# A change to a kernel

A Trainium2 kernel in raw Bass. Each change is traced through the code before it is run; then its result is given, and at the end why.

## The inputs

From the reference program:

~~~python
D_MODEL = 1024
BATCH = 1
SEQ = 256
DEPTH = 2
DEC_BATCH = 8
DEC_SEQ = 8
PAST_LEN = 2048
PAGE_SIZE = 128
N_META = 16
GDN_HEADS = 4
GDN_DK = 128
GDN_DV = 128
GDN_QK_W = GDN_HEADS * GDN_DK
GDN_V_W = GDN_HEADS * GDN_DV
GDN_CONV = 4
GDN_CONV_CH = 2 * GDN_QK_W + GDN_V_W
CHUNK = 64
SC_CH = D_MODEL - GDN_V_W
SC_CONV = 3
D_FF = 2816
NORM_EPS = 1e-6
L2_EPS = 1e-6
OFF_Q = 0
OFF_K = OFF_Q + GDN_QK_W
OFF_V = OFF_K + GDN_QK_W
OFF_Z = OFF_V + GDN_V_W
OFF_BETA = OFF_Z + GDN_V_W
OFF_A = OFF_BETA + GDN_HEADS
OFF_B = OFF_A + GDN_HEADS
OFF_C = OFF_B + SC_CH
OFF_H = OFF_C + SC_CH
PROJ_W = OFF_H + SC_CH
kernel_name = "hymba_gdn_shortconv_macaron_step"
_drawn_inputs = setup_inputs
def setup_inputs(seed: int = 0) -> dict:
    key = jax.random.key(seed)
    ks = jax.random.split(key, 20)
    nrm = jax.random.normal
    dt = jnp.exp(jax.random.uniform(ks[9], (DEPTH, GDN_HEADS), minval=math.log(1e-3), maxval=math.log(1e-1)))
    return {
        "x_prompt": nrm(ks[0], (BATCH, SEQ, D_MODEL), jnp.float32),
        "x_sample": nrm(ks[1], (DEC_BATCH, DEC_SEQ, D_MODEL), jnp.float32),
        "state_gdn": 0.1 * nrm(ks[2], (DEPTH, DEC_BATCH, GDN_HEADS, GDN_DK, GDN_DV), jnp.float32),
        "cache_gdn_conv": nrm(ks[3], (DEPTH, DEC_BATCH, GDN_CONV - 1, GDN_CONV_CH), jnp.float32),
        "cache_sconv": nrm(ks[4], (DEPTH, DEC_BATCH, SC_CONV - 1, SC_CH), jnp.float32),
        "meta_tokens": nrm(ks[5], (N_META, D_MODEL), jnp.float32),
        "w_in": nrm(ks[6], (DEPTH, D_MODEL, PROJ_W), jnp.float32) * D_MODEL ** -0.5,
        "w_out": nrm(ks[7], (DEPTH, D_MODEL, D_MODEL), jnp.float32) * D_MODEL ** -0.5,
        "conv_gdn": nrm(ks[8], (DEPTH, GDN_CONV, GDN_CONV_CH), jnp.float32) * GDN_CONV ** -0.5,
        "conv_sc": nrm(ks[10], (DEPTH, SC_CONV, SC_CH), jnp.float32) * SC_CONV ** -0.5,
        "a_log": jnp.log(jax.random.uniform(ks[11], (DEPTH, GDN_HEADS), minval=1.0, maxval=16.0)),
        "dt_bias": dt + jnp.log(-jnp.expm1(-dt)),
        "gdn_norm": 1.0 + 0.01 * nrm(ks[12], (DEPTH, GDN_DV), jnp.float32),
        "norm_gains": 1.0 + 0.01 * nrm(ks[13], (DEPTH, 6, D_MODEL), jnp.float32),
        "ffn1_gate": nrm(ks[14], (DEPTH, D_MODEL, D_FF), jnp.float32) * D_MODEL ** -0.5,
        "ffn1_up": nrm(ks[15], (DEPTH, D_MODEL, D_FF), jnp.float32) * D_MODEL ** -0.5,
        "ffn1_down": nrm(ks[16], (DEPTH, D_FF, D_MODEL), jnp.float32) * D_FF ** -0.5,
        "ffn2_gate": nrm(ks[17], (DEPTH, D_MODEL, D_FF), jnp.float32) * D_MODEL ** -0.5,
        "ffn2_up": nrm(ks[18], (DEPTH, D_MODEL, D_FF), jnp.float32) * D_MODEL ** -0.5,
        "ffn2_down": nrm(ks[19], (DEPTH, D_FF, D_MODEL), jnp.float32) * D_FF ** -0.5,
    }
def setup_inputs(seed=0):
    import zlib
    import numpy as np
    out = dict(_drawn_inputs(seed))
    spreads = {}
    factors = {}
    for name, (base, spread) in spreads.items():
        noise = np.random.default_rng([zlib.crc32(name.encode()), seed]).standard_normal(out[name].shape)
        drawn = base * np.exp(spread * noise) if base else spread * noise
        out[name] = jnp.asarray(drawn.astype(out[name].dtype))
    for name, factor in factors.items():
        out[name] = (out[name] * factor).astype(out[name].dtype)
    return out
~~~

## The kernel

This version passes the check below. Parts that the changes do not touch are left out, as marked.

~~~python
import itertools
from contextlib import ExitStack
import numpy as np
import concourse.bass as bass
from concourse import mybir
F32 = mybir.dt.float32
F32R = mybir.dt.float32r
ALU = mybir.AluOpType
ACT = mybir.ActivationFunctionType
P = 128
DEPTH = 2
D_MODEL = 1024
KT = D_MODEL // P
HEADS = 4
N_PROMPT, N_META = 256, 16
SEQS, SEQ_T = 8, 8
N_SAMPLE = SEQS * SEQ_T
T = N_PROMPT + N_SAMPLE + N_META
TT = 3
TP = TT * P
C_TILE = 2
META_AT = N_SAMPLE
D_FF = 2816
FT = D_FF // P
# ... lines 25 to 27 left out
EPS = 1e-6
# ... lines 29 to 47 left out
PR_IN = N_UP + N_DOWN
PR_OUT = PR_IN + 2 * N_IN
PRODUCTS = 2 * (N_UP + N_DOWN) + 2 * N_IN + 2 * N_OUT
# ... lines 51 to 57 stand in the diff
PART_KT = [(0, 3), (3, 6), (6, KT)]
# ... lines 59 to 65 stand in the diff
READ_AT, OUT_AT = 35, 49
TILES = [("qkv", n) for n in range(6)] + [("z", 0), ("qkv", 6), ("qkv", 7), ("z", 1), ("qkv", 8), ("z", 2), ("qkv", 9), ("z", 3),
                                         ("qkv", 10), ("qkv", 11)] + [("b", n) for n in range(4)]
# ... lines 69 to 81 left out
def delta_stages():
    after = {("kst",): [(("vt", C_TILE), LAG)]}
    for n, t in enumerate(ORDER):
        levels = LEVELS[t]
        after["vt", t] = []
        after["unit", t] = []
# ... lines 88 to 106 stand in the diff
        after["nv", t] = [(inverse, LAG), (read, LAG), (("vt", t), LAG)]
        after["o", t] = [(("nv", t), LAG), (("kt", t), LAG)]
        after["st", t] = [(("o", t), 0), (("kt", t), LAG)]
# ... lines 110 to 114 left out
    for half in range(2):
# ... lines 116 to 121 left out
    pairs = [(h, half) for half in range(2) for h in range(HEADS)]
    for k, (h, half) in enumerate(pairs):
# ... lines 124 to 133 left out
def mixer_steps():
# ... lines 135 to 137 left out
    slot_work = [[] for _ in range(end)]
# ... lines 139 to 146 left out
    slot_work[gates_at + 1] += [("gb", ORDER[1])]
    slot_work[gates_at + 2] += [("gb", ORDER[2]), ("table",)]
# ... lines 149 to 167 stand in the diff
        slot_work[scores_at + 2 * n + 1].append(("kk", t))
    for i in range(QKV_T + 4, tiles - 1):
# ... lines 170 to 172 left out
        at = (TILE_OF["z", n] + 1 - first) * PARTS
# ... lines 174 to 183 left out
    for n in range(READS):
        slot_work[READ_AT + n].append(("read", n))
    slot_work[OUT_AT].append(("oC",))
# ... lines 187 to 193 stand in the diff
            followers[other].append((name, lag))
    earliest = {("vt", t): silu_end + 3 for t in ORDER}
# ... lines 196 to 202 left out
    at = {}
# ... lines 204 to 238 left out
    for step in mixer_steps():
        if step[0] in EVACUATED_BY and step != ("o", C_TILE):
# ... lines 241 to 246 left out
    def __init__(self, sem, per_layer=0, by=1):
        self.sem, self.per, self.by = sem, per_layer, by
    def at(self, n, layer=0):
        return (layer * self.per + n + 1) * self.by
class Chain:
    def __init__(self, engine, sem):
        self.engine, self.sem, self.n = engine, sem, 0
    def step(self, ins):
        ins.then_inc(self.sem, 1)
        self.n += 1
        self.engine.wait_ge(self.sem, self.n)
def decoder_trunk(nc, io):
    ctx = ExitStack()
    with ctx:
        cursor = [(nc.sbuf_base + 63) // 64 * 64]
        def place(name, shape, dt, at):
            return nc.alloc_sbuf_tensor_at(name, shape, dt, offset=at)
        def region(nbytes):
            at = cursor[0]
            cursor[0] = (at + nbytes + 31) // 32 * 32
            return at
        def size(shape):
            return int(np.prod(shape[1:])) * 4
        def sb(name, shape, dt=F32):
            return place(name, shape, dt, region(size(shape)))
        def stack(at, *specs):
            out = []
            for name, shape, dt in specs:
                out.append(place(name, shape, dt, at))
                at += (size(shape) + 31) // 32 * 32
            return out, at
# ... lines 278 to 290 left out
        EPSC = sb("EPSC", [P, 2])
        HIST_G = sb("HIST_G", [P, DEPTH, QKV_T, SEQS, G_HIST])
# ... lines 293 to 308 stand in the diff
        ACCX = sb("ACCX", [P, TP])
        TMP = [sb(f"TMP{i}", [P, T]) for i in range(2)]
# ... lines 311 to 318 left out
        SSQ = sb("SSQ", [P, TT, 2 * HEADS])
        h_at = region(2 * FT * T * 4)
        (HH, HL), h_end = stack(h_at, ("HH", [P, FT, T], F32R), ("HL", [P, FT, T], F32R))
        (KTL, MI, _), e_end = stack(h_at, ("KTL", [P, TT, HEADS, P], F32), ("MI", [P, C_TILE, HEADS, P], F32),
                                    ("VSPARE", [P, HEADS, P], F32))
        (EXT,), at = stack(e_end - size([P, 2 * HEADS, G_LEN]), ("EXT", [P, QKV_T, G_LEN], F32))
        (OH, _, OL), _ = stack(at, ("OH", [P, HEADS, TP], F32R), ("OV", [P, HEADS, TP], F32),
                                  ("OL", [P, HEADS, TP], F32R))
        (QKV, UEXT, ZS, BY, QKM), at = stack(
            at, ("QKV", [P, QKV_T, TP], F32), ("UEXT", [P, 4, S_LEN], F32), ("ZS", [P, HEADS, T], F32),
# ... lines 329 to 341 stand in the diff
        SQ8 = place("SQ8", [P, KT, T], F32, at - size([P, KT, T]))
        g_at = region(8 * T * 4)
# ... lines 344 to 346 left out
        (VS, CV0, CV1, RB2), at = stack(g_at, ("VS", [P, TT, HEADS, P], F32), ("CV0", [P, G_LEN], F32),
                                   ("CV1", [P, G_LEN], F32), ("RB2", [P, T], F32))
# ... lines 349 to 354 left out
        (DA, EGB, KST), at = stack(y_at, ("DA", [P, TT, HEADS, P], F32), ("EGB", [P, HEADS, P], F32),
                                   ("KST", [P, HEADS, P], F32))
# ... lines 357 to 362 left out
        XB = {0: XM0[:, :, :], 1: XM1[:, :, :], 2: EGB[:, :, :]}
        NVP = DA
        PS = ctx.enter_context(nc.psum_tensor("PS", [P, 8, 512], F32))
        GROUP_ORDER, LEFT_PSUM, N_EVAC = delta_groups()
        GROUP_INDEX = {name: n for n, name in enumerate(GROUP_ORDER)}
        def sig(name, per, by=1):
            return Signal(ctx.enter_context(nc.semaphore(name)), per, by)
        def sem(name):
            return ctx.enter_context(nc.semaphore(name))
# ... lines 372 to 386 left out
        gate_scaled, up_scaled, silu_done, h_full, h_hi, h_lo = (
            sig(n, 2 * FT) for n in ("gate_scaled", "up_scaled", "silu_done", "h_full", "h_hi", "h_lo"))
        hist_set = sig("hist_set", 1)
# ... lines 390 to 396 stand in the diff
        seq_read, seq_keys, seq_out = sig("seq_read", 1), sig("seq_keys", 1), sig("seq_out", 1)
        new_hist, qk_hist = sig("new_hist", 2), sig("qk_hist", 1)
        key_norm, seq_copied = sig("key_norm", 1), sig("seq_copied", 1)
        small = sig("small", 1 + TT)
        to_act, to_dve = sig("to_act", 3 + TT), sig("to_dve", 1 + TT)
# ... lines 402 to 408 stand in the diff
        kst_zero = sig("kst_zero", 1)
        seq_spread = sig("seq_spread", 2 * HEADS)
# ... lines 411 to 416 left out
        def mask(name, width=P):
            return MK[:, MASKS.index(name), 0:width]
# ... lines 419 to 428 left out
        def heads_bank(name):
            return PS[:, 5 + GROUP_INDEX[name] % 3, :].rearrange("p (h n) -> p h n", h=HEADS)
# ... lines 431 to 443 stand in the diff
        P16 = PS[:, 4, 0:48].rearrange("p (t c) -> p t c", t=TT)
        CUM = PS[:, 5 + GROUP_INDEX["cum",] % 3, :]
# ... lines 446 to 452 stand in the diff
        (BETA, G, GC, EG, NEG_EG, KTS, EL, NK, CK, WQ, RO, T0, T1, T2, T3, T4) = (TOK[:, i, :, :] for i in range(16))
        def qT(cols):
# ... lines 455 to 459 left out
        def tcols(t):
            return slice(t * P, (t + 1) * P)
# ... lines 462 to 472 left out
        STEPS = mixer_steps()
# ... lines 474 to 476 left out
        NTH = {step: sum(other[0] == step[0] for other in STEPS[:n]) for n, step in enumerate(STEPS)}
        SEQ_NAMES = [name for name in GROUP_ORDER if name[0] == "sn"]
        SEQ_BUF = [SB0, SB1]
        def quad(n):
# ... lines 481 to 487 stand in the diff
            return (layer * CHUNKS + c) % SLOTS
        def loads_before(layer, c, half):
# ... lines 490 to 507 left out
        def silu_of(kind, n, layer):
            return act_out.at(SILUS.index((kind, n)), layer)
# ... lines 510 to 514 left out
        def _(sp):
# ... lines 516 to 523 left out
            def load_half(layer, c, half):
                slot, cols = slot_of(layer, c), piece(c, half)
# ... lines 526 to 578 left out
        def _(pool):
# ... lines 580 to 585 left out
            for layer in range(DEPTH):
# ... lines 587 to 599 left out
                for step in STEPS:
                    what, t = step[0], step[-1]
                    if what == "evac" and TILES[t][0] == "qkv":
# ... lines 603 to 605 left out
                        ins = pool.tensor_copy(NEW_G[:, n, 1:, :], seqs(EXT[:, n, G_SEQ0:])[:, :, SEQ_T:])
                        if n == 2 * HEADS - 1:
# ... lines 608 to 617 stand in the diff
                            pool.wait_ge(new_hist.sem, new_hist.at(0, layer))
                            pool.dma_start(io["new_g"][layer], NEW_G[:, :, :, :]).then_inc(hist_out.sem, 16)
# ... lines 620 to 635 left out
        def _(act):
            ch = Chain(act, chain_act)
            def split_high(layer, c, half):
                if layer == DEPTH:
                    return
                slot, cols = slot_of(layer, c), piece(c, half)
                act.wait_ge(*landed(layer, c, half))
                act.activation(WH[slot][:, cols], RAW[slot][:, cols], ACT.Copy).then_inc(split_hi.sem, 1)
# ... lines 644 to 724 left out
                        act.wait_ge(act_out.sem, silu_of("qkv", n - 4, layer))
# ... lines 726 to 731 left out
                    act.wait_ge(act_out.sem, silu_of("qkv", QKV_T - 4 + n, layer))
# ... lines 733 to 746 left out
            def evacuated(ins):
                ins.then_inc(evac["act"].sem, 1)
            def group(name, layer):
                act.wait_ge(filled.sem, filled.at(GROUP_INDEX[name], layer))
                return heads_bank(name)
# ... lines 752 to 756 left out
            def mixer(layer):
                act.preload_act_table(ACT.Exp)
                for step in STEPS:
# ... lines 760 to 766 left out
                    elif what == "sq":
                        act.wait_ge(act_out.sem, silu_of("qkv", t, layer))
                        if t >= 2:
                            act.wait_ge(sq_summed.sem, sq_summed.at(t - 2, layer))
                        act.activation(SQX[t % 2][:, :], QKV[:, t, :], ACT.Square).then_inc(qk_sq.sem, 1)
# ... lines 772 to 782 left out
                    elif what == "cum":
                        act.wait_ge(filled.sem, filled.at(GROUP_INDEX[step], layer))
# ... lines 785 to 789 left out
                    elif what == "key_norms":
                        act.wait_ge(to_act.sem, to_act.at(2, layer))
                        act.activation(NK, SSQ[:, :, HEADS:], ACT.Sqrt).then_inc(key_norm.sem, 1)
                    elif what == "gb":
                        act.wait_ge(dd_raw.sem, dd_raw.at(NTH[step], layer))
                        act.activation(DA[:, t, :, :], DA[:, t, :, :], ACT.Exp).then_inc(dd_exp.sem, 1)
                        evacuated(act.activation(QKM[:, t, :, :], heads_bank(step), ACT.Exp))
                    elif what == "vt":
                        act.wait_ge(key_norm.sem, key_norm.at(0, layer))
# ... lines 799 to 818 stand in the diff
                        if t == 0:
                            act.wait_ge(filled.sem, filled.at(GROUP_INDEX["y", C_TILE, LEVELS[C_TILE][-1]], layer))
                        else:
                            act.wait_ge(filled.sem, filled.at(GROUP_INDEX["kst",], layer))
# ... lines 823 to 826 left out
                    elif what == "key_twin":
                        act.wait_ge(key_lo.sem, key_lo.at(NTH["key_lo", t], layer))
                        one, two = KEY_LO[t]
                        act.activation(KSP[t][quad(two), :, :], KSP[t][quad(one), :, :].bitcast(F32),
                                       ACT.Copy).then_inc(key_twin.sem, 1)
# ... lines 832 to 836 left out
                    elif what == "val_twin":
                        act.wait_ge(val_lo.sem, val_lo.at(NTH["val_lo", t], layer))
                        one, two = VAL_LO[t]
                        act.activation(VSP[t][quad(two), :, :], VSP[t][quad(one), :, :].bitcast(F32),
                                       ACT.Copy).then_inc(val_twin.sem, 1)
                    elif what == "read" and t == READS - 1:
                        act.wait_ge(seq_read.sem, seq_read.at(0, layer))
                        act.wait_ge(kst_zero.sem, kst_zero.at(0, layer))
                        act.activation(KST[:, :, 0:N_SAMPLE], READ_QK[:, :, 1, :], ACT.Copy).then_inc(seq_keys.sem, 1)
                    elif what == "o" and t == C_TILE:
                        act.wait_ge(seq_out.sem, seq_out.at(0, layer))
                        act.activation(kT(tcols(t)), SEQ_READ, ACT.Copy)
                        act.activation(vT(tcols(t)), SEQ_READ, ACT.Square).then_inc(seq_copied.sem, 1)
# ... lines 850 to 855 left out
                    elif what == "rob":
                        act.wait_ge(o_full.sem, o_full.at(NTH[step], layer))
                        cols = slice(t * P, min((t + 1) * P, mixed(layer)))
# ... lines 859 to 908 left out
        def _(dve):
            ch = Chain(dve, chain_dve)
            def split_low(layer, c, half):
                if layer == DEPTH:
                    return
                slot, cols = slot_of(layer, c), piece(c, half)
# ... lines 915 to 947 left out
            def boundary(layer, j):
# ... lines 949 to 960 left out
                def add(m):
# ... lines 962 to 1068 left out
            def group(name, layer):
                dve.wait_ge(filled.sem, filled.at(GROUP_INDEX[name], layer))
                return heads_bank(name)
            def evacuated(ins):
                ins.then_inc(evac["dve"].sem, 1)
            def own(name, layer):
                dve.wait_ge(evac["dve"].sem, evac["dve"].at(LEFT_PSUM[name][1], layer))
            def act_group(name, layer):
                dve.wait_ge(evac["act"].sem, evac["act"].at(LEFT_PSUM[name][1], layer))
            def mixer(layer):
                for step in STEPS:
# ... lines 1080 to 1086 left out
                    elif what == "gate_read":
                        dve.wait_ge(filled.sem, filled.at(GROUP_INDEX["gate_rows",], layer))
                        evacuated(dve.tensor_tensor(ACCX[0:4 * HEADS, 0:T], GATE_ROWS, RB[0:4 * HEADS, :], ALU.mult))
                    elif what == "gate_cols":
                        dve.wait_ge(small.sem, small.at(0, layer))
# ... lines 1092 to 1098 left out
                    elif what == "gate_g":
# ... lines 1100 to 1108 left out
                        dve.tensor_tensor(SEQ_G, G[:, C_TILE, :].unsqueeze(2).to_broadcast(shape),
                                          IND[:, :].unsqueeze(1).to_broadcast(shape), ALU.mult).then_inc(gate_g.sem, 1)
                    elif what == "cum":
                        dve.wait_ge(filled.sem, filled.at(GROUP_INDEX[step], layer))
                        ch.step(dve.tensor_copy(GC, GCOL))
                        dve.tensor_tensor(T2, GLAST, GC, ALU.subtract).then_inc(to_act.sem, 1)
                    elif what == "norms":
# ... lines 1116 to 1125 stand in the diff
                        ch.step(dve.tensor_scalar(WQ, SSQ[:, :, 0:HEADS], EPS * P, None, ALU.mult))
                    elif what == "gb":
                        gb = group(step, layer)
# ... lines 1129 to 1132 left out
                    elif what == "qk":
                        group(step, layer)
                        act_group(("gb", t), layer)
                        dve.tensor_tensor(qT(tcols(t)), qT(tcols(t)), QKM[:, t, :, :], ALU.mult).then_inc(q_decayed.sem, 1)
                        dve.wait_ge(q_decayed.sem, q_decayed.at(NTH[step], layer))
                        dve.wait_ge(dd_exp.sem, dd_exp.at(NTH[step], layer))
                        evacuated(dve.tensor_tensor(QKM[:, t, :, :], group(step, layer), DA[:, t, :, :], ALU.mult))
                    elif what == "kk":
# ... lines 1141 to 1144 left out
                                                           ALU.mult, ALU.mult)
                        evacuated(ins)
                    elif what == "unit":
# ... lines 1148 to 1158 stand in the diff
                        dve.transpose(flat(NB[t][:, :, :]), flat(MB[t][:, :, :])).then_inc(turned.sem, 1)
# ... lines 1160 to 1193 stand in the diff
                        act_group(("vt", t), layer)
                        ks = group(step, layer)
# ... lines 1196 to 1212 left out
                    elif what == "key_lo":
                        dve.wait_ge(key_hi.sem, key_hi.at(NTH["key_hi", t], layer))
                        dve.tensor_tensor(KSP[t][quad(KEY_LO[t][0]), :, :], KTL[quad(t), C_TILE, :, :],
                                          KSP[t][quad(t), :, :].bitcast(F32), ALU.subtract).then_inc(key_lo.sem, 1)
                    elif what == "val_lo":
                        dve.wait_ge(val_hi.sem, val_hi.at(NTH["val_hi", t], layer))
                        dve.tensor_tensor(VSP[t][quad(VAL_LO[t][0]), :, :], NVP[quad(t), C_TILE, :, :],
                                          VSP[t][quad(t), :, :].bitcast(F32), ALU.subtract).then_inc(val_lo.sem, 1)
                    elif what == "spread":
                        _, h, half = step
# ... lines 1223 to 1231 left out
                    elif what == "sn":
                        _, h, half = step
# ... lines 1234 to 1246 left out
                    elif what == "rob":
                        cols = slice(t * P, min((t + 1) * P, mixed(layer)))
# ... lines 1249 to 1260 left out
                    elif what == "o_low":
                        cols = slice(t * P, min((t + 1) * P, mixed(layer)))
# ... lines 1263 to 1315 left out
        def _(pe):
# ... lines 1317 to 1323 left out
            def split(layer, c, half):
                pe.wait_ge(split_lo.sem, split_lo.at(PIECE[c] + half, layer))
# ... lines 1326 to 1443 left out
            def evacuated(name, layer):
                engine, count = LEFT_PSUM[name]
                pe.wait_ge(evac[engine].sem, evac[engine].at(count, layer))
# ... lines 1447 to 1452 left out
            def per_head_products(name, layer, lhsT, rhs, transpose=False):
# ... lines 1454 to 1460 left out
                ins.then_inc(filled.sem, 1)
# ... lines 1462 to 1466 left out
            def mixer(layer):
                def mirror_made(t, m):
                    pe.wait_ge(mirrored.sem, mirrored.at(NTH["mirror", t, m], layer))
                if layer == 0:
                    pe.wait_ge(in_masks, 64)
                for step in STEPS:
# ... lines 1473 to 1475 left out
                    elif what == "part":
                        _, i, part = step
# ... lines 1478 to 1488 left out
                    elif what == "sq_sum":
                        pe.wait_ge(qk_sq.sem, qk_sq.at(t, layer))
# ... lines 1491 to 1497 stand in the diff
                        for kt in range(KT):
                            xh, xl = x_tile(kt, T)
# ... lines 1500 to 1509 left out
                        ins.then_inc(filled.sem, 1)
                    elif what == "gate_cols":
# ... lines 1512 to 1514 left out
                        ins.then_inc(small.sem, 1)
                    elif what == "cum":
# ... lines 1517 to 1523 left out
                        ins.then_inc(filled.sem, 1)
# ... lines 1525 to 1527 left out
                    elif what == "qk":
                        pe.wait_ge(act_out.sem, silu_of("qkv", 2 * HEADS - 1, layer))
# ... lines 1530 to 1532 left out
                    elif what == "vt":
                        pe.wait_ge(act_out.sem, silu_of("qkv", QKV_T - 1, layer))
                        per_head_products(step, layer, lambda h: vT(tcols(t))[:, h, :], None, transpose=True)
                    elif what == "x":
                        _, t, m = step
                        if m == 2:
# ... lines 1539 to 1557 stand in the diff
                    elif what == "y":
                        _, t, m = step
                        evacuated(("x", t, m), layer)
                        if m > 2:
                            mirror_made(t, m // 2)
# ... lines 1563 to 1588 stand in the diff
                        if t == 0:
                            pe.wait_ge(states_in.sem, states_in.at(0, layer))
                            pe.wait_ge(proj_read.sem, proj_read.at(3, layer))
                            pe.wait_ge(q_decayed.sem, q_decayed.at(ORDER.index(C_TILE), layer))
                        for s in range(half * SEQS // 2, (half + 1) * SEQS // 2):
                            own = slice(s * SEQ_T, (s + 1) * SEQ_T)
                            cols = slice(N_PROMPT + s * SEQ_T, N_PROMPT + (s + 1) * SEQ_T)
# ... lines 1596 to 1617 left out
                    elif what == "nv":
                        evacuated(("kst",) if t == C_TILE else ("ks", t), layer)
                        if t == C_TILE:
# ... lines 1621 to 1632 stand in the diff
                        evacuated(("kt", t), layer)
                        part = slice(META_AT, META_AT + N_META) if t == C_TILE else slice(0, P)
                        per_head_products(step, layer, lambda h: KTL[part, t, h, :], lambda h: NVP[part, t, h, :])
                    elif what == "o" and t != C_TILE:
                        evacuated(("nv", t), layer)
                        pe.wait_ge(q_decayed.sem, q_decayed.at(ORDER.index(t), layer))
# ... lines 1639 to 1644 left out
                        ins.then_inc(filled.sem, 1)
                    elif what == "sn":
                        _, h, half = step
                        pe.wait_ge(key_twin.sem, key_twin.at(NTH["key_twin", half], layer))
                        pe.wait_ge(seq_spread.sem, seq_spread.at(NTH[step], layer))
                        bank_free(step, layer)
                        pe.matmul(heads_bank(step), KSP[half][:, h, :], SEQ_BUF[NTH[step] % 2][:, :, :],
                                  start=True, stop=True).then_inc(filled.sem, 1)
                    elif what == "o_cols":
# ... lines 1654 to 1657 left out
                        pe.wait_ge(to_act.sem, to_act.at(2 + NTH[step], layer))
# ... lines 1659 to 1661 left out
                        ins.then_inc(small.sem, 1)
# ... lines 1663 to 1700 left out
def constants():
    at = np.arange(P)
# ... lines 1703 to 1705 left out
    found = {
        "ident": row == col, "ones": row >= 0, "incl_full": row <= col, "incl_seq": (row <= col) & same,
# ... lines 1708 to 1714 stand in the diff
        found[f"bar_{name}"] = np.where(found[f"incl_{name}"], 0.0, BARRED)
# ... lines 1716 to 1728 stand in the diff
    a = a.reshape(*a.shape[:-1], a.shape[-1] // P, P)
    return np.moveaxis(a, -1, 0)
def layout(a):
# ... lines 1732 to 1737 left out
    def pairs(w):
# ... lines 1739 to 1786 left out
~~~

## The check

Each version is built for the chip and then run in the instruction-level simulator with its race detector on. The run must end, and the outputs must be finite and agree with the reference within bounds. A version can fail by a data race, a semaphore race, a deadlock, NaN or inf, wrong values, a read of memory that it has not written, or a refusal by the build. The simulator fills memory that was never written with NaN and refuses most reads of bytes that still belong to an earlier tile. The race detector takes semaphore waits and drains, with what follows from them, as order. Queue order serves between TensorE's matmuls and transposes, except in the row-tile case below; on another engine it does not order a compute instruction's write after an earlier compute instruction's read, whatever the distance. It also counts as data races, when nothing orders them, two engines on one PSUM bank and 32-partition quadrant, reads included; two matmuls from different row tiles of one tiling mode into one bank and quadrant; and two Pool instructions in which different Q7 cores both read or both write the same 16 partitions, the cores being counted from each operand's start partition. A wait on an engine's compute instruction covers its earlier compute instructions. Most reads of SBUF or PSUM bytes last written under another tensor's name are refused, padding included.

## Change 1, to the kernel above

~~~diff
--- before.py
+++ after.py
@@ -51,7 +51,7 @@
 C_GAIN, C_CG, C_CS, C_GN = 0, 48, 96, 108
 N_PAR = 109
 MASKS = ["ident", "ones", "incl_full", "incl_seq", "same_seq", "bar_full", "bar_seq"]
-SMALL_MASKS = ["pair", "ident", "lv2", "lv4", "lv8", "lv8_meta", "lv16"]
+SMALL_MASKS = ["pair", "ident", "lv2", "lv4", "lv8", "lv8_meta", "lv16", "lv32"]
 LEVELS = {0: [2, 4, 8, 16, 32, 64], 1: [2, 4, 8, 16, 32, 64], 2: [2, 4, 8]}
 ORDER = [2, 0, 1]
 PARTS = 3
@@ -59,7 +59,7 @@
 LAG = 2
 PER_SLOT = 2
 NO_PRODUCTS = ("unit", "nt", "o_inv", "o_low", "spread", "key_hi", "key_lo", "key_twin", "val_hi", "val_lo", "val_twin", "mirror", "place")
-SQUARE = 32
+SQUARE, HALF = 32, 64
 BEHIND = ("rob", "o_inv", "o_low")
 QUAD = 32
 READS = 2 * HEADS
@@ -88,19 +88,16 @@
         after["nt", t] = [(("unit", t), 1)]
         for m in levels:
             after["x", t, m] = [(("nt", t), 1) if m == 2 else (("y", t, m // 2), LAG)]
-            if m == SQUARE:
+            if m == HALF:
                 after["place", t] = [(("mirror", t, m // 2), 1)]
-            if m == 2 * SQUARE:
-                after["x", t, m].append((("place", t), 1))
-                after["yt", t, m] = [(("x", t, m), LAG)]
+                after["yt", t, m] = [(("x", t, m), LAG), (("mirror", t, m // 2), 1)]
                 continue
             after["y", t, m] = [(("x", t, m), LAG)]
             if m > 2:
                 after["y", t, m].append((("mirror", t, m // 2), 1))
-            if m < SQUARE:
-                after["mirror", t, m] = [(("y", t, m), 1)]
+            after["mirror", t, m] = [(("y", t, m), 1)]
         inverse = ("mirror", t, levels[-1]) if t == C_TILE else ("yt", t, levels[-1])
-        after["kt", t] = [(inverse, 1)] if t == C_TILE else [(("x", t, levels[-1]), 1)]
+        after["kt", t] = [(inverse, 1)]
         if n > 0:
             after["ks", t] = [(("st", ORDER[n - 1]), LAG), (("vt", t), LAG)]
         read = ("ks", t) if n > 0 else ("kst",)
@@ -149,19 +146,20 @@
     tile = [TILE_OF["qkv", n] for n in range(QKV_T)]
     conv_at = {n: max(5 + 2 * (n - 4), (tile[n] - first) * PARTS + 4) for n in range(4, QKV_T)}
     sq_at, rows_at = {0: 2, 1: 3}, {}
-    for i in range(HEADS):
+    for i in range(2 * HEADS):
         if i >= 2:
             sq_at[i] = max(conv_at[i] + 2 if i in conv_at else 0, rows_at[i - 2])
         rows_at[i] = max(sq_at[i] + 2, rows_at[i - 1] + 1 if i else 6)
         slot_work[rows_at[i]].append(("sq_sum", i))
-        if i + 2 < HEADS and rows_at[i] >= (conv_at[i + 2] + 2 if i + 2 in conv_at else 0):
+        if i + 2 < 2 * HEADS and rows_at[i] >= (conv_at[i + 2] + 2 if i + 2 in conv_at else 0):
             slot_work[rows_at[i]].append(("sq", i + 2))
             sq_at[i + 2] = rows_at[i]
     for i, at in conv_at.items():
         slot_work[at] += [("tap", tile[i]), ("conv", tile[i])]
         slot_work[at + 1].append(("silu", tile[i]))
-    scores_at = conv_at[2 * HEADS - 1] + 4
-    slot_work[scores_at - 1] += [("kt", t) for t in ORDER]
+        if i < 2 * HEADS and sq_at[i] > rows_at[i - 2]:
+            slot_work[sq_at[i]].append(("sq", i))
+    scores_at = rows_at[2 * HEADS - 1] + 1
     slot_work[scores_at].append(("norms",))
     for n, t in enumerate(ORDER):
         slot_work[scores_at + 2 * n].append(("qk", t))
@@ -187,7 +185,6 @@
     slot_work[end - 3].append(("hi", N_IN - 1, 0))
     slot_work[end - 2] += [("lo", N_IN - 1, 0), ("hi", N_IN - 1, 1)]
     after = delta_stages()
-    after = {name: [need for need in before if need[0][0] != "kt"] for name, before in after.items() if name[0] != "kt"}
     followers = {name: [] for name in after}
     for name, before in after.items():
         for other, lag in before:
@@ -293,16 +290,13 @@
         HIST_S = sb("HIST_S", [P, DEPTH, 4, SEQS, S_HIST])
         GATE_P = sb("GATE_P", [P, DEPTH, 2, HEADS])
         MK = sb("MK", [P, len(MASKS), P])
-        SMK = sb("SMK", [P, len(SMALL_MASKS), SQUARE])
+        SMK = sb("SMK", [P, len(SMALL_MASKS), HALF])
         IND = sb("IND", [P, SEQS + 1])
         IND4 = sb("IND4", [P, SEQS // 2])
         RB = sb("RB", [P, T])
         sq_at = region(3 * TP * 4)
         (SQX0, SQX1, ACCY), sq_end = stack(sq_at, ("SQX0", [P, TP], F32), ("SQX1", [P, TP], F32), ("ACCY", [P, TP], F32))
-        half = [P, HEADS, 2 * SQUARE]
-        (XM0, N64_0, XM1, N64_1), xm_end = stack(
-            sq_at, ("XM0", half, F32), ("N64_0", half, F32), ("XM1", half, F32), ("N64_1", half, F32))
-        inverse_at = [region(2 * size([P, HEADS, SQUARE])) for t in range(C_TILE)]
+        (XM0, XM1), xm_end = stack(sq_at, ("XM0", [P, HEADS, P], F32), ("XM1", [P, HEADS, P], F32))
         SQX = [SQX0, SQX1]
         assert xm_end <= sq_end - (TP - T) * 4
         SQY = [sb(f"SQY{i}", [P, TP]) for i in range(2)]
@@ -329,13 +323,12 @@
             ("BY", [P, 4, T], F32), ("QKM", [P, TT, HEADS, P], F32))
         assert at <= h_end, (at - h_at, h_end - h_at)
         per_tile = size([P, HEADS, P])
-        NB, MB, N64 = [], [], []
+        NB, MB = [], []
         for t in range(TT):
-            pair = [(f"NB{t}", [P, HEADS, SQUARE], F32), (f"MB{t}", [P, HEADS, SQUARE], F32)]
-            (nb, mb), _ = stack(h_at + (TT + C_TILE) * per_tile if t == C_TILE else inverse_at[t], *pair)
+            home = h_at + (TT + C_TILE if t == C_TILE else t) * per_tile
+            (nb, mb), _ = stack(home, (f"NB{t}", [P, HEADS, HALF], F32), (f"MB{t}", [P, HEADS, HALF], F32))
             NB.append(nb)
             MB.append(mb)
-        N64 = [N64_0, N64_1]
         SB0 = place("SB0", [P, HEADS, P], F32R, at - (TT - C_TILE) * per_tile)
         SB1 = place("SB1", [P, HEADS, P], F32R, sq_at)
         VSP0 = place("VSP0", [P, HEADS, P], F32R, h_at + (TT + C_TILE) * per_tile)
@@ -390,7 +383,7 @@
         proj_read = sig("proj_read", 2 * N_IN)
         tap0, conv_done = sig("tap0", QKV_T + 4), sig("conv_done", QKV_T)
         act_out = sig("act_out", QKV_T + 4)
-        qk_sq, sq_summed = sig("qk_sq", HEADS), sig("sq_summed", HEADS)
+        qk_sq, sq_summed = sig("qk_sq", 2 * HEADS), sig("sq_summed", 2 * HEADS)
         mix_y, mix_hi, mix_lo = sig("mix_y", 4), sig("mix_hi", 2), sig("mix_lo", 2)
         o_hi, o_lo = sig("o_hi", TT), sig("o_lo", TT)
         q_decayed = sig("q_decayed", TT)
@@ -402,7 +395,7 @@
         gate_g = sig("gate_g", 1)
         dd_raw, dd_exp = sig("dd_raw", TT), sig("dd_exp", TT)
         pair_set, turned = sig("pair_set", TT), sig("turned", TT)
-        mirrored = sig("mirrored", sum(m < SQUARE for levels in LEVELS.values() for m in levels))
+        mirrored = sig("mirrored", sum(m < HALF for levels in LEVELS.values() for m in levels))
         inverse_blank, placed = sig("inverse_blank", 1), sig("placed", C_TILE)
         filled = sig("filled", len(GROUP_ORDER))
         evac = {"dve": sig("evac_dve", N_EVAC["dve"]), "act": sig("evac_act", N_EVAC["act"])}
@@ -431,13 +424,13 @@
         def small_mask(name):
             return SMK[:, SMALL_MASKS.index(name), :]
         def block(b):
-            return slice(b * SQUARE, (b + 1) * SQUARE)
+            return slice(b * HALF, (b + 1) * HALF)
         def small_bank(name, n):
             return heads_bank(name)[:, :, 0:n]
         def even(ap, m):
             return ap.rearrange("p h (b two m) -> p h b two m", two=2, m=m)[:, :, :, 0, :]
         def half_bank(name, m):
-            return small_bank(name, SQUARE // 2).rearrange("p h (b m) -> p h b m", m=m)
+            return small_bank(name, HALF // 2).rearrange("p h (b m) -> p h b m", m=m)
         def flat(ap):
             return ap.rearrange("p h n -> p (h n)")
         GATE_ROWS = PS[0:4 * HEADS, 5 + GROUP_INDEX["gate_rows",] % 3, 0:T]
@@ -446,7 +439,7 @@
         GCOL = CUM[:, 24:36].rearrange("p (t h) -> p t h", t=TT)
         GLAST = CUM[:, 36:48].rearrange("p (t h) -> p t h", t=TT)
         SEQ_GL = CUM[:, 48:84].rearrange("p (h s) -> p h s", h=HEADS)
-        Q_COLS = PS[:, 4, 48:60].rearrange("p (t c) -> p t c", t=TT)
+        QK_COLS = PS[:, 4, 48:72].rearrange("p (t c) -> p t c", t=TT)
         O_COLS = PS[:, 4, 72:84].rearrange("p (t h) -> p t h", t=TT)
         Y_COLS, X_COLS = PS[:, 7, 400:400 + TT], PS[:, 6, 400:400 + TT]
         Y_ROWS, X_ROWS = PS[:, 7, 0:TP], PS[:, 6, 0:TP]
@@ -481,7 +474,6 @@
             return slice(n * QUAD, (n + 1) * QUAD)
         KEY_HI, KEY_LO = [(0, 1), (0, 1)], [(2, 3), (2, 3)]
         VAL_HI, VAL_LO = [(0, 2), (1, 3)], [(1, 3), (0, 2)]
-        KEYS_LAST = [step[1] for step in STEPS if step[0] == "kt"][-1]
         SILUS = [TILES[step[1]] for step in STEPS if step[0] == "silu"]
         program = ctx.enter_context(nc.Block())
         def slot_of(layer, c):
@@ -608,10 +600,7 @@
                             ins.then_inc(qk_hist.sem, 1)
                             pool.wait_ge(qk_hist.sem, qk_hist.at(0, layer))
                             pool.wait_ge(conv_done.sem, conv_done.at(n, layer))
-                            pool.memset(MI[:, :, :, :], 0.0)
-                            pool.wait_ge(sq_summed.sem, sq_summed.at(HEADS - 1, layer))
-                            for home in N64:
-                                ins = pool.memset(home[0:2 * SQUARE, :, :], 0.0)
+                            ins = pool.memset(MI[:, :, :, :], 0.0)
                             ins.then_inc(inverse_blank.sem, 1)
                         if n == QKV_T - 1:
                             ins.then_inc(new_hist.sem, 1)
@@ -799,20 +788,14 @@
                         scaled_copy(VS[:, t, :, :], step, layer, NK[:, t, :])
                     elif what == "kt":
                         act.wait_ge(evac["act"].sem, evac["act"].at(LEFT_PSUM["cum",][1], layer))
-                        keys = group(step, layer)
-                        if NTH[step] == 0:
-                            act.wait_ge(qk_hist.sem, qk_hist.at(0, layer))
-                        for h in range(HEADS):
-                            ins = act.activation(KTL[:, t, h, :], keys[:, h, :], ACT.Square,
-                                                 accum_out=SSQ[:, t, HEADS + h:HEADS + h + 1])
-                        ch.step(ins)
+                        if t != C_TILE:
+                            act.wait_ge(filled.sem, filled.at(GROUP_INDEX["yt", t, LEVELS[t][-1]], layer))
+                            act.wait_ge(placed.sem, placed.at(NTH["place", t], layer))
                         scaled_copy(KTL[:, t, :, :], step, layer, KTS[:, t, :])
                     elif what == "place":
                         act.wait_ge(inverse_blank.sem, inverse_blank.at(0, layer))
-                        act.wait_ge(mirrored.sem, mirrored.at(NTH["mirror", t, SQUARE // 2], layer))
+                        act.wait_ge(mirrored.sem, mirrored.at(NTH["mirror", t, SQUARE], layer))
                         for b in range(2):
-                            act.activation(N64[t][block(b), :, block(b)], NB[t][block(b), :, :], ACT.Copy)
-                        for b in (3, 2, 1, 0):
                             ins = act.activation(MI[block(b), t, :, block(b)], MB[t][block(b), :, :], ACT.Copy)
                         ins.then_inc(placed.sem, 1)
                     elif what == "key_hi":
@@ -1116,10 +1099,8 @@
                         ch.step(dve.tensor_tensor(RB2[:, :], RB[:, :], RB[:, :], ALU.mult))
                         act_group(("cum",), layer)
                         ch.step(dve.tensor_scalar(NEG_EG, EG, -1.0, None, ALU.mult))
-                        dve.wait_ge(sq_summed.sem, sq_summed.at(HEADS - 1, layer))
-                        act_group(("kt", KEYS_LAST), layer)
-                        dve.tensor_scalar(SSQ[:, :, 0:HEADS], Q_COLS, EPS, None, ALU.add)
-                        ch.step(dve.tensor_scalar(SSQ[:, :, HEADS:], SSQ[:, :, HEADS:], EPS, None, ALU.add))
+                        dve.wait_ge(sq_summed.sem, sq_summed.at(2 * HEADS - 1, layer))
+                        ch.step(dve.tensor_scalar(SSQ[:, :, :], QK_COLS, EPS, None, ALU.add))
                         dve.reciprocal(T0, SSQ[:, :, HEADS:]).then_inc(to_act.sem, 1)
                         dve.wait_ge(to_act.sem, to_act.at(2, layer))
                         dve.tensor_tensor(CK, T0, BETA, ALU.mult)
@@ -1148,11 +1129,11 @@
                         if NTH[step] == 0:
                             dve.wait_ge(qk_hist.sem, qk_hist.at(0, layer))
                         own(("kk", t), layer)
-                        for b in range(P // SQUARE):
-                            pairs = small_mask("pair")[block(b), :].unsqueeze(1).to_broadcast([SQUARE, HEADS, SQUARE])
+                        for b in range(2):
+                            pairs = small_mask("pair")[block(b), :].unsqueeze(1).to_broadcast([HALF, HEADS, HALF])
                             ins = dve.tensor_tensor(MB[t][block(b), :, :], DA[block(b), t, :, block(b)], pairs, ALU.mult)
                         ch.step(ins)
-                        ident = small_mask("ident").unsqueeze(1).to_broadcast([P, HEADS, SQUARE])
+                        ident = small_mask("ident").unsqueeze(1).to_broadcast([P, HEADS, HALF])
                         dve.tensor_tensor(MB[t][:, :, :], ident, MB[t][:, :, :], ALU.subtract).then_inc(pair_set.sem, 1)
                     elif what == "nt":
                         dve.wait_ge(pair_set.sem, pair_set.at(NTH["unit", t], layer))
@@ -1160,34 +1141,30 @@
                     elif what == "mirror":
                         _, t, m = step
                         own(("y", t, m), layer)
-                        dve.transpose(flat(MB[t][:, :, :]), flat(NB[t][:, :, :])).then_inc(mirrored.sem, 1)
+                        if m < SQUARE:
+                            ins = dve.transpose(flat(MB[t][:, :, :]), flat(NB[t][:, :, :]))
+                        else:
+                            for low in range(0, P, HALF):
+                                top, bottom = slice(low, low + SQUARE), slice(low + SQUARE, low + HALF)
+                                ins = dve.transpose(MB[t][top, :, SQUARE:HALF], NB[t][bottom, :, 0:SQUARE])
+                        ins.then_inc(mirrored.sem, 1)
                     elif what == "x":
                         _, t, m = step
                         group(step, layer)
-                        if m == 2 * SQUARE:
+                        if m == HALF:
                             evacuated(dve.tensor_copy(XB[t][m:P, :, 0:m], heads_bank(step)[m:P, :, 0:m]))
-                        elif m == SQUARE:
-                            for b in (1, 3):
-                                ins = dve.tensor_copy(XB[t][block(b), :, 0:m], small_bank(step, m)[block(b), :, :])
-                            evacuated(ins)
                         else:
                             name = "lv8_meta" if t == C_TILE and m == 8 else f"lv{m}"
-                            low = small_mask(name)[:, 0:SQUARE // 2].unsqueeze(1).to_broadcast([P, HEADS, SQUARE // 2])
-                            evacuated(dve.tensor_tensor(XB[t][:, :, 0:SQUARE // 2], small_bank(step, SQUARE // 2), low, ALU.mult))
+                            low = small_mask(name)[:, 0:HALF // 2].unsqueeze(1).to_broadcast([P, HEADS, HALF // 2])
+                            evacuated(dve.tensor_tensor(XB[t][:, :, 0:HALF // 2], small_bank(step, HALF // 2), low, ALU.mult))
                     elif what == "y":
                         _, t, m = step
                         group(step, layer)
-                        if m == SQUARE:
-                            dve.wait_ge(inverse_blank.sem, inverse_blank.at(0, layer))
-                            out = small_bank(step, m)
-                            dve.tensor_scalar(N64[t][block(1), :, block(0)], out[block(1), :, :], -1.0, None, ALU.mult)
-                            dve.tensor_scalar(MI[block(2), t, :, block(3)], out[block(2), :, :], -1.0, None, ALU.mult)
-                            evacuated(dve.tensor_scalar(MI[block(0), t, :, block(1)], out[block(0), :, :], -1.0, None, ALU.mult))
-                        else:
-                            evacuated(dve.tensor_tensor(even(NB[t][:, :, :], m), even(NB[t][:, :, :], m), half_bank(step, m),
-                                                        ALU.subtract))
+                        evacuated(dve.tensor_tensor(even(NB[t][:, :, :], m), even(NB[t][:, :, :], m), half_bank(step, m),
+                                                    ALU.subtract))
                     elif what == "yt":
                         _, t, m = step
+                        dve.wait_ge(inverse_blank.sem, inverse_blank.at(0, layer))
                         evacuated(dve.tensor_scalar(MI[0:m, t, :, m:P], group(step, layer)[0:m, :, 0:m], -1.0, None, ALU.mult))
                     elif what in ("kst", "ks"):
                         t = C_TILE if what == "kst" else t
@@ -1491,7 +1468,7 @@
                         if t == 0:
                             pe.wait_ge(to_act.sem, to_act.at(0, layer))
                         for q in range(TT):
-                            ins = pe.matmul(Q_COLS[:, q, t:t + 1], SQX[t % 2][:, tcols(q)], mask("ones", 1), start=True, stop=True)
+                            ins = pe.matmul(QK_COLS[:, q, t:t + 1], SQX[t % 2][:, tcols(q)], mask("ones", 1), start=True, stop=True)
                         ins.then_inc(sq_summed.sem, 1)
                     elif what == "gate_rows":
                         pe.wait_ge(w8_lo.sem, w8_lo.at(0, layer))
@@ -1539,19 +1516,13 @@
                             pe.wait_ge(turned.sem, turned.at(NTH["nt", t], layer))
                         else:
                             evacuated(("y", t, m // 2), layer)
-                        if m == 2 * SQUARE:
-                            pe.wait_ge(placed.sem, placed.at(NTH["place", t], layer))
                         bank_free(step, layer)
                         out = heads_bank(step)
                         for h in range(HEADS):
-                            if m == 2 * SQUARE:
-                                ins = pe.matmul(out[m:P, h, 0:m], DA[0:m, t, h, m:P], N64[t][0:m, h, :], start=True, stop=True)
-                            elif m == SQUARE:
-                                for b in (0, 2):
-                                    ins = pe.matmul(out[block(b + 1), h, 0:m], DA[block(b), t, h, block(b + 1)],
-                                                    NB[t][block(b), h, :], start=True, stop=True)
+                            if m == HALF:
+                                ins = pe.matmul(out[m:P, h, 0:m], DA[0:m, t, h, m:P], NB[t][0:m, h, :], start=True, stop=True)
                             else:
-                                for b in range(P // SQUARE):
+                                for b in range(2):
                                     ins = pe.matmul(half_bank(step, m)[block(b), h, :, :], DA[block(b), t, h, block(b)],
                                                     even(NB[t][block(b), :, :], m)[:, h, :, :], start=True, stop=True)
                         ins.then_inc(filled.sem, 1)
@@ -1563,26 +1534,20 @@
                         bank_free(step, layer)
                         out = heads_bank(step)
                         for h in range(HEADS):
-                            if m == SQUARE:
-                                pe.matmul(out[block(1), h, 0:m], MB[t][block(1), h, :], XB[t][block(1), h, 0:m], start=True, stop=True)
-                                for b in (0, 2):
-                                    ins = pe.matmul(out[block(b), h, 0:m], XB[t][block(b + 1), h, 0:m], MB[t][block(b + 1), h, :],
-                                                    start=True, stop=True)
-                            else:
-                                for b in range(P // SQUARE):
-                                    ins = pe.matmul(out[block(b), h, 0:SQUARE // 2], MB[t][block(b), h, :],
-                                                    XB[t][block(b), h, 0:SQUARE // 2], start=True, stop=True)
+                            for b in range(2):
+                                ins = pe.matmul(out[block(b), h, 0:HALF // 2], MB[t][block(b), h, :],
+                                                XB[t][block(b), h, 0:HALF // 2], start=True, stop=True)
                         ins.then_inc(filled.sem, 1)
                     elif what == "yt":
                         _, t, m = step
                         evacuated(("x", t, m), layer)
+                        mirror_made(t, m // 2)
                         bank_free(step, layer)
                         for h in range(HEADS):
-                            ins = pe.matmul(heads_bank(step)[0:m, h, 0:m], XB[t][m:P, h, 0:m], MI[m:P, t, h, m:P],
+                            ins = pe.matmul(heads_bank(step)[0:m, h, 0:m], XB[t][m:P, h, 0:m], MB[t][m:P, h, :],
                                             start=True, stop=True)
                         ins.then_inc(filled.sem, 1)
                     elif what == "kt":
-                        pe.wait_ge(act_out.sem, silu_of("qkv", 2 * HEADS - 1, layer))
                         per_head_products(step, layer, lambda h: kT(tcols(t))[:, h, :], None, transpose=True)
                     elif what == "read":
                         h, half = t // 2, t % 2
@@ -1621,12 +1586,13 @@
                             mirror_made(t, LEVELS[t][-1])
                             bank_free(step, layer)
                             for h in range(HEADS):
-                                for b in range(P // SQUARE):
+                                for b in range(2):
                                     ins = pe.matmul(heads_bank(step)[block(b), h, :], MB[t][block(b), h, :], VS[block(b), t, h, :],
                                                     start=True, stop=True)
                             ins.then_inc(filled.sem, 1)
                         else:
                             evacuated(("yt", t, LEVELS[t][-1]), layer)
+                            pe.wait_ge(placed.sem, placed.at(NTH["place", t], layer))
                             per_head_products(step, layer, lambda h: MI[:, t, h, :], lambda h: VS[:, t, h, :])
                     elif what == "st":
                         evacuated(("nv", t), layer)
@@ -1708,7 +1674,7 @@
         "same_seq": same,
         "pair": (row + 1 == col) & (row % 2 == 0),
     }
-    for m in (2, 4, 8, 16):
+    for m in (2, 4, 8, 16, 32):
         found[f"lv{m}"] = (row // (2 * m) == col // (2 * m)) & (row // m % 2 == 1) & (col // m % 2 == 0)
     found["lv8_meta"] = found["lv8"] & (row >= META_AT)
     for name in ("full", "seq"):
@@ -1716,13 +1682,13 @@
     masks = np.stack([np.broadcast_to(found[name], (P, P)) for name in MASKS], axis=1).astype(np.float32)
     ind = (chunk[:, None] == np.arange(SEQS + 1)[None, :]).astype(np.float32)
     ind4 = (at[:, None] % QUAD // SEQ_T == np.arange(SEQS // 2)[None, :]).astype(np.float32)
-    small = np.zeros((P, len(SMALL_MASKS), SQUARE), np.float32)
-    inside = at % SQUARE
+    small = np.zeros((P, len(SMALL_MASKS), HALF), np.float32)
+    inside = at % HALF
     for n, name in enumerate(SMALL_MASKS):
-        width = SQUARE if name in ("pair", "ident") else SQUARE // 2
-        m = 0 if width == SQUARE else int(name[2:].split("_")[0])
+        width = HALF if name in ("pair", "ident") else HALF // 2
+        m = 0 if width == HALF else int(name[2:].split("_")[0])
         j = np.arange(width)
-        cols = j if width == SQUARE else j // m * 2 * m + j % m
+        cols = j if width == HALF else j // m * 2 * m + j % m
         small[:, n, 0:width] = found[name][row, at[:, None] - inside[:, None] + cols[None, :]]
     return masks, small, ind, ind4
 def features_first(a):
~~~

### Trace

1. Hunks in order.
 - `SMALL_MASKS` gains `lv32`. `HALF = 64` is new.
 - The stage graph now has y and mirror at m=32. `place` comes after mirror 32, and `kt` comes after the inverse.
 - The `sq` schedule covers 8 tiles, `scores_at` moves, and the filter that pulled out `kt` goes.
 - SMK becomes [P,8,64]. XM0 and XM1 become full width, and N64 and `inverse_at` go.
 - NB and MB are 64 wide, at `h_at + t*per_tile` for t=0,1.
 - `qk_sq` and `sq_summed` are 8 per layer. `mirrored` counts m<64. `block` is 64 rows.
 - `QK_COLS` is bank 4, columns 48:72.
 - Pool clears only MI. ACT `kt` and `place`, DVE norms, unit, mirror, x, y and yt, and the matching PE products and masks are rewritten.

2. Semaphore counts. `mirrored`: levels below 64 number 5+5+3=13, and mirror steps exist for m=2..32 twice and for 2, 4, 8 once, also 13. `placed` has 2 per layer, with `place` only where m==HALF. `sq_summed` gets 8 increments, and norms waits for `at(2 * HEADS - 1)`. All agree.

3. Sq schedule. The value of `first` is in left-out lines, so 4 is taken as a trial. `conv_at` is 5, 7, 13, 16 for tiles 4..7. Rows 0..3 fall at 6, 7, 8, 9. sq2 and sq3 are appended at 6 and 7, sq4 at 8 (8>=7) and sq5 at 9 (9>=9). Rows 4 and 5 are at 10 and 11. For sq6, 10<15, so the first append is skipped, and the conv loop adds it at 15 since 15>10. sq7 goes in at 18 since 18>11. sq4 is not doubled, because 8>8 is false. Rows 6 and 7 are 17 and 20, and `scores_at`=21. With `first`=3, sq4 is due at 9, skipped at row 2 (8<9) and appended by the conv loop (9>8). Each sq follows its silu by at least a slot, and sq6 waits for sum 4, already issued on PE. No cycle results.

4. PSUM bank 4. `QK_COLS` ends at 72, where `O_COLS` begins, and P16 ends at 48. DVE reads it only after `sq_summed` 7. The first sum waits for `to_act.at(0)`. The reads of P16 are left out, but that same wait covered sums 1..3 before. SSQ is [P,3,8] and so is `QK_COLS`. The padding columns of the key tiles are squared too; the `kk` product of columns 256:384 already read them, so they are written.

5. Space. SMK grows from 896 to 2048 bytes, and two 1024-byte regions vanish, so the net is -896. XM0+XM1 is 4096 bytes against 4608-192=4416, so the assert holds.

6. Can XM0 be written while SQX is in use? DVE's first write is x(0,2), and DVE waited in norms for `sq_summed` 7, which covers PE's reads of ACT's squares. XM1 heads 2 and 3 reach ACCY bytes 3072..4096, precisely where N64_1 stood, cleared early and read late. The use of ACCY is not printed, but a user after Pool's memset would have destroyed N64_1's zeros.

7. NB and MB for t=0,1 take 1024+1024 bytes, exactly KTL tile t. They also overlap EXT tiles 0..2. Could unit(0) overwrite EXT still being read? Unit(2) waits for `qk_hist` (Pool). Conv readers: PE's qk waits for silu 7, which follows conv 7, and `own(("kk", t), layer)` descends from that PE stream. This is ordered.

8. Could ACT `kt` overwrite live NB/MB? The readers are PE x64 (NB), PE yt (MB), DVE mirror 32 and ACT place. ACT waits for filled yt, which covers both PE reads, and for `placed`; place itself waited for mirror 32. All are closed. KTL is then wholly rewritten under its own name before st reads it, with `kt` ahead of `o` and `st` in the graph.

9. The removed `qk_hist` wait in `kt`. The first kt is for tile 2. PE had waited for `turned`, which follows unit(2)'s `qk_hist` wait, before it issued kt, so `filled` carries that order. The removed `act_out` wait on PE kt is covered by the same wait in PE qk. Is kT still intact this late? Tile 2 columns of kT are overwritten by ACT at `o`, after ACT's own wait for filled kt.

10. The algebra at 64. A DVE transpose works on 32×32 blocks in place, so off-diagonal blocks would be misplaced for m<32. They are zero then: `pair` entries (even row, next column) stay inside a 32 block, and lv2..lv16 masks do too. For m=32, `even(NB,32)` is columns 0:32, and lv32 keeps rows 32:64 of each half. y subtracts into NB[bottom,0:32]. Mirror transposes that into MB[top, :, 32:64], which is the transposed place; the MB diagonals come from mirror 16. NB and MB are complete.

11. Legality of that transpose. The operands are [32,4,32] with head step 64, where others were flat 2-D. Input starts at 32 or 96 and output at 0 or 64, all quadrant starts, with one input. Streamed in order, each 32 columns is one head's block. The Trainium skill's VectorE page gives 32×32 blocks and states nothing against a strided form. Builder treatment is unseen.

12. Level 64. x uses DA[0:64, 64:128] transposed with NB[0:64]. yt uses XB[64:128] with MB[64:128], which equals the former MI quarter. MI gets two 64-blocks from place and the upper corner from yt, and the lower corner keeps Pool's zeros. DVE yt and ACT place both wait for `inverse_blank`, and nv waits for both yt and `placed`. XB reads cover only written columns: 0:32 in y, rows 64:128 columns 0:64 in yt.

13. Same-engine hazards on DVE. y32 writes NB after mirror 16 read it: DVE waits for filled y32, and PE waited for mirrored 16 first. Mirror 32 over mirror 16's MB is covered by `own`. PE's y32 read of MB precedes its evacuation.

14. Row tiles. x and y send row tile b into partitions 64b..64b+63 only. x64 is row 0 into quadrants 2 and 3, and yt is row 64 into quadrants 0 and 1. No quadrant gets two row tiles within a group, and `bank_free` separates groups. C_TILE nv follows the same pattern, with zero off-diagonals.

15. Could `place` be issued after `kt` on ACT? No step lists `place` as a predecessor now, and ACT `kt` waits for `placed`, its own engine's signal. Earliest slots: place at y32+2, x64 at y32+2, yt at y32+4, kt at y32+5. `place` is in NO_PRODUCTS, so it likely takes no product room. The scheduler lines are left out, so the three-slot margin is all that can be shown.

16. Weighing. The riskiest new access is KTL over NB/MB, closed by the filled-yt and `placed` waits. What remains open is a late `place` (deadlock) and the strided transpose. Neither is shown to fail, so the forecast is a pass.

Verdict before the run: it passes the check (chance of passing: 79 in 100).

### Result

The version passed the check.

## Why change 1 passed

A near version failed with a data race:

~~~text
RaceCondition: Single-core race (core 0)
WRITE(KTL_97) without proper synchronization with prior op READ(MB0_110) which is Activation instruction #280, but this WRITE is only synchronized with Activation instructions through #279.
Prior Instruction I-1391 : ACT Activation wait:S[mirrored]>=12 out=[dt.float32@MI_98_set:[[1024, 64], [128, 4], [1, 64]]] in=[dt.float32@MB0_110_set:[[256, 64], [1, 256]], 0, 1, 0] func=ActivationFunctionType.Copy 
Current Instruction I-1408 : ACT Activation out=[dt.float32@KTL_97_set+256:[[1536, 128], [1, 128]]] in=[dt.float32@PS_set+3840:[[4096, 128], [1, 128]], 0, dt.float32@TOK_89_set+62:[[192, 128], [1, 1]], 0] func=ActivationFunctionType.Copy 
~~~

From that version to this one:

~~~diff
--- before.py
+++ after.py
@@ -791,4 +791,5 @@
                         if t != C_TILE:
                             act.wait_ge(filled.sem, filled.at(GROUP_INDEX["yt", t, LEVELS[t][-1]], layer))
+                            act.wait_ge(placed.sem, placed.at(NTH["place", t], layer))
                         scaled_copy(KTL[:, t, :, :], step, layer, KTS[:, t, :])
                     elif what == "place":
~~~

The riskiest new access is ACT's `scaled_copy(KTL[:, t, :, :], ...)` over `MB{t}`. The change puts NB and MB for tiles 0 and 1 at `h_at + t * per_tile`. Each takes 4·64·4 = 1024 bytes, so the pair fills KTL tile t's 2048 bytes: NB lies under heads 0 and 1, MB under heads 2 and 3.

MB's last readers are PE's `yt` product and ACT's own `place` copies. The filled-`yt` wait covers PE's reads. It does not cover `place`, as the message's #279 shows: `yt` waits for evacuated `x`, for `mirror_made(t, m // 2)` and, in `bank_free`, for an earlier group, none of them a wait for `placed`. The line that covers it is `act.wait_ge(placed.sem, placed.at(NTH["place", t], layer))`.

The near version lacks only that line. Its message names a `place` copy reading MB0 (#280, out MI) and a write at `KTL_97_set+256`, head 2 of tile 0, where MB0 begins. Its source `PS_set+3840` is bank 7, head 2. The ACT write was synchronized only through #279.

The deciding rule is the stated check: outside TensorE, queue order does not order a compute instruction's write after an earlier compute instruction's read. The message applies it within ACT. In the kernel before the change, NB and MB for tiles 0 and 1 had their own `inverse_at` regions, so `kt` never wrote over them.

The trace in hindsight. The forecast was right. Step 8 decided it: it listed PE's and DVE's readers plus ACT's `place`, and closed them with filled `yt` and `placed`. Step 7 supplied the overlap. 

Recounted and agreeing: 13 mirror steps, 8 `sq_summed` increments, net -896 bytes, 4096 against 4416, slots up to 20 with `scores_at` 21, and `kt` at y32+5.

The pass settles step 15's late `place` and, for the checker, step 11's strided transpose; the chip's handling of the latter is not run. Step 3 rested on a trial `first`. Step 7's EXT overlap rested on the unprinted `G_LEN`, step 6's ACCY use on unprinted lines, and step 15 on unprinted scheduler lines.

To carry over. When a change moves scratch under a buffer written later, list every last reader, including those on the writer's own engine, and find for each a semaphore wait or an explicit drain that covers it; a wait on another engine's product may cover only some of them.
